# A change to a kernel

A Trainium2 kernel in Tile for eight cores. Each change is traced through the code before it is run; then its result is given, and at the end why.

## The inputs

From the reference program:

~~~python
D_MODEL = 1024
BATCH = 1
SEQ = 256
DEPTH = 2
N_MEM = 256
XA_HEADS = 4
XA_HEAD_DIM = D_MODEL // XA_HEADS
HEAD_DIM = 64
DIL_GROUPS = ((128, 1), (512, 4), (2048, 16))
N_DIL = len(DIL_GROUPS)
HEADS_PER_GROUP = 8
ATT_WIDTH = N_DIL * HEADS_PER_GROUP * HEAD_DIM
ATT_OUT = HEADS_PER_GROUP * HEAD_DIM
SSD_EXPAND = 2
SSD_INNER = SSD_EXPAND * D_MODEL
SSD_HEAD_DIM = 64
SSD_HEADS = SSD_INNER // SSD_HEAD_DIM
SSD_STATE = 128
SSD_GROUPS = 8
SSD_CONV = 4
SSD_CHUNK = 128
SSD_CONV_CH = SSD_INNER + 2 * SSD_GROUPS * SSD_STATE
N_BRANCH = 2
IN_WIDTH = 3 * ATT_WIDTH + SSD_INNER + SSD_CONV_CH + SSD_HEADS + N_BRANCH * D_MODEL
D_FF = 2816
N_SUBNORMS = 8
EPS = 1e-6
kernel_name = "hybrid_dilated_attn_ssd_macaron_trunk"
~~~

The reference program's inputs, by name, type and shape, before any split over the cores:

~~~text
x: bfloat16 [1, 256, 1024]
mem: bfloat16 [1, 256, 1024]
norm_g: bfloat16 [2, 8, 1024]
ffn1_gate: bfloat16 [2, 1024, 2816]
ffn1_up: bfloat16 [2, 1024, 2816]
ffn1_down: bfloat16 [2, 2816, 1024]
w_in: bfloat16 [2, 1024, 12832]
b_gate: bfloat16 [2, 2048]
conv_w: bfloat16 [2, 4, 4096]
conv_b: bfloat16 [2, 4096]
dt_bias: bfloat16 [2, 32]
a_log: bfloat16 [2, 32]
d_skip: bfloat16 [2, 32]
ssd_norm_g: bfloat16 [2, 2048]
w_att_out: bfloat16 [2, 512, 1024]
w_ssd_out: bfloat16 [2, 2048, 1024]
w_o: bfloat16 [2, 1024, 1024]
mem_norm_g: bfloat16 [2, 1024]
xa_wq: bfloat16 [2, 1024, 1024]
xa_wk: bfloat16 [2, 1024, 1024]
xa_wv: bfloat16 [2, 1024, 1024]
xa_wo: bfloat16 [2, 1024, 1024]
ffn2_gate: bfloat16 [2, 1024, 2816]
ffn2_up: bfloat16 [2, 1024, 2816]
ffn2_down: bfloat16 [2, 2816, 1024]
~~~

## The kernel

This version passes the check below. Parts that the changes do not touch are left out, as marked.

~~~python
import numpy as np
import ml_dtypes
import concourse.bass as bass
from concourse import mybir
F32 = mybir.dt.float32
BF = mybir.dt.bfloat16
ALU = mybir.AluOpType
ACT = mybir.ActivationFunctionType
AX = mybir.AxisListType
NEG = -1e30
GROUPS = [list(range(8))]
NLE = "natural_log_exp_and_others"
# ... lines 13 to 35 left out
def _const_table():
# ... lines 37 to 41 left out
    def add(name, a):
# ... lines 43 to 46 left out
    add("ident", (p == f))
    add("ones1024", np.full((128, 128), 1.0 / 1024))
    add("ones512", np.full((128, 128), 1.0 / 512))
    add("ones256", np.full((128, 128), 1.0 / 256))
    add("U", (p <= f))
    add("negU", -1.0 * (p <= f))
    add("SL", (p > f))
    add("NEGM", np.where(f < p, NEG, 0.0))
    def amask(q0, nk, order):
# ... lines 56 to 58 left out
        ms = [
# ... lines 60 to 63 left out
        return np.concatenate([np.where(ms[i], 0.0, NEG) for i in order], axis=1)
    add("M0", amask(0, 128, (0, 2, 1)))
    add("M1", amask(128, 256, (0, 2, 1)))
    return np.concatenate(parts, axis=1).astype(ml_dtypes.bfloat16), cols
class K:
    def __init__(self, tc, ins, outs):
# ... lines 70 to 77 left out
        self.last = None
    def act(self, out, in_, func, table=False, **kw):
        i = self.nc.scalar.activation(out, in_, func, **kw)
        if table:
            self.dep(i, self.switch)
            self.since.append(i)
        return i
    def dep(self, a, b):
        if b is None:
            return
        self.tc.add_manual_dep(
# ... lines 89 to 91 left out
            reason="activation table order",
# ... lines 93 to 100 left out
    def tt(self, out, a, b, op):
        return self.nc.vector.tensor_tensor(out, a, b, op)
    def mm(self, out, lhsT, rhs, start, stop, **kw):
        return self.nc.tensor.matmul(out, lhsT, rhs, start=start, stop=stop, **kw)
    def evac(self, out, in_, eng=None):
        if eng is None:
            eng = self.flip
            self.flip ^= 1
        if eng:
            return self.nc.scalar.copy(out, in_)
        return self.nc.vector.tensor_copy(out, in_)
    def c(self, name):
        o, n = self.cols[name]
        return self.cst[:, o : o + n]
    def psA(self, name):
        return self.pA.tile([128, 512], F32, name=name, tag="A")
    def psS(self, name):
        return self.pS.tile([128, 512], F32, name=name, tag="S")
    def warm(self, ps, n):
        w = self.c("ident").unsqueeze(1).to_broadcast([128, 4, 128])
        for _ in range(n):
            self.nc.tensor.matmul(ps[:, 0:512].rearrange("p (a b) -> p a b", a=4), self.c("ident"), w, start=True, stop=True)
    def warm_on(self, ps, x, n):
        w = x.unsqueeze(1).to_broadcast([128, 4, 128])
        for _ in range(n):
            self.nc.tensor.matmul(ps[:, 0:512].rearrange("p (a b) -> p a b", a=4), self.c("ident"), w, start=True, stop=True)
# ... lines 127 to 129 left out
    def pop(self):
        key, cost, alloc, fn, last = self.lq.pop(0)
# ... lines 132 to 142 left out
        if last:
            self.loaded.add(key)
# ... lines 145 to 159 left out
        K, F = v.shape[1], v.shape[2]
# ... lines 161 to 169 left out
    def exchange(self, out, in_, **kw):
# ... lines 171 to 174 left out
        ) as cc:
            (rv,) = cc.sems
            inc = cc.remote_dma_broadcast_einops(out, in_, remote_sem=rv, **kw)
            cc.wait_inc(rv, inc, acquire=[out])
# ... lines 179 to 182 left out
    def uk(self, uT, k):
        return uT[k // 4][:].rearrange("p r (b t) -> p r b t", t=32)[:, :, k % 4, :]
    def gather(self, out, in_):
        self.exchange(out, in_, repeat="R P F -> S P R F")
    def g(self, l, n):
        return self.G[:, l * 64 + n * 8 : l * 64 + n * 8 + 8].unsqueeze(2).to_broadcast([128, 8, 32])
    def load_params(self, pid):
# ... lines 190 to 206 left out
        for h in range(2):
            e.dma_start(
                out=self.dcol[64 * h : 64 * h + 64, :, :],
                in_=dsv[h].unsqueeze(0).to_broadcast([64, 2, 2]),
# ... lines 211 to 213 left out
        e.dma_start(out=self.dtb[:], in_=ins["dt_bias"][:, :].unsqueeze(0).to_broadcast([128, 2, 4]))
        self.al = self.cp.tile([128, 2, 4], BF, name="al")
        e.dma_start(out=self.al[:], in_=ins["a_log"][:, :].unsqueeze(0).to_broadcast([128, 2, 4]))
        self.Q = Q
    def params2(self):
        nc = self.nc
        ps = self.psS("psP")
        self.mm(ps[:, 0:64], self.Q[:], self.c("ident")[0:64, 0:64], True, True)
# ... lines 222 to 227 left out
        self.act(self.expA[:], self.al[:], ACT.Exp, table=True)
    def make_diag(self, l):
# ... lines 230 to 233 left out
        def part(lo, hi):
            for i in range(lo, hi):
                if i % 2:
                    self.nc.scalar.mul(d[:, i, :], self.c("ident"), cols[i])
                else:
                    self.nc.vector.tensor_scalar(d[:, i, :], self.c("ident"), cols[i], None, ALU.mult)
        return part
    def q_ffn(self, l, w):
# ... lines 242 to 246 left out
        src = ins[f"ffn{w}_down"][l]
        p = self.pieces(view(0), ins[f"ffn{w}_gate"][l], 2) + self.pieces(view(1), ins[f"ffn{w}_up"][l], 2)
        p += self.pieces(lambda t: down(t)[:, 0:2, :], src[0:256, :], 1)
        p.append((0.6, lambda t: self.nc.sync.dma_start(out=down(t)[0:96, 2, :], in_=src[256:352, :])))
        self.qload(f"ffn{w}_{l}", lambda: self.wp.tile([128, 8704], BF, name=f"ffn{w}_{l}", tag="ffn", bufs=2), p)
    def ffn_w(self, l, w):
        t = self.need(f"ffn{w}_{l}")
        r = {nm: t[:, 2816 * i : 2816 * i + 2816].rearrange("p (k f) -> p k f", k=8) for i, nm in enumerate(("gate", "up"))}
        r["down"] = t[:, 5632:8704].rearrange("p (k f) -> p k f", k=3)
        return r
# ... lines 257 to 296 left out
    def q_xa(self, l):
# ... lines 298 to 303 left out
        self.qload(f"xa{l}", lambda: self.wp.tile([128, 8192], BF, name=f"xa{l}", tag="ffn", bufs=2), p)
# ... lines 305 to 324 left out
    def load_xa(self, l):
        X = self.wp.tile([128, 8192], BF, name=f"xa{l}", tag="ffn", bufs=2)
# ... lines 327 to 345 left out
    def mem_norm(self):
        r = self.cp.tile([128, 1], F32, name="memr")
        self.act(r[:], self.memss[:], ACT.Ln, table=True, scale=1.0 / 1024, bias=self.eps[:])
        self.act(r[:], r[:], ACT.Exp, table=True, scale=-0.5)
        self.nc.vector.tensor_scalar(self.memh[:], self.mem[:], r[:], None, ALU.mult)
    def mem_T(self):
        mT = self.cp.tile([128, 8, 128], BF, name="memT")
        f = mT[:].rearrange("p k m -> p (k m)")
        for h in range(2):
            ps = self.psA("psmem")
            for k in range(4):
                self.mm(ps[:, k * 128 : k * 128 + 128], self.memh[:, (4 * h + k) * 128 : (4 * h + k) * 128 + 128], self.c("ident"), True, True)
            self.evac(f[:, 512 * h : 512 * h + 512], ps[:], 1)
# ... lines 359 to 371 left out
    def xa_q(self, l, ws):
        wqT = self.wk.tile([128, 2, 1024], BF, name="wqT")
        for d in range(2):
            for h in range(2):
                ps = self.psA("pswq")
                for i in range(4):
                    k = 4 * h + i
                    self.mm(ps[:, i * 128 : i * 128 + 128], ws["xa_wq"][:, k, d * 128 : d * 128 + 128], self.c("ident"), True, True)
                self.evac(wqT[:, d, 512 * h : 512 * h + 512], ps[:], 1 if l == 0 else h)
# ... lines 381 to 384 left out
    def xa_kv_ev(self, ws, which=(0, 1), veng=0):
        for i in which:
# ... lines 387 to 389 left out
            if i:
                self.evac(of, ws["pskv"][i][:, 0:256], veng)
# ... lines 392 to 394 left out
    def xa_kv_mm(self, ws, mn, which=(0, 1)):
        for i in which:
            nm = ("xa_wk", "xa_wv")[i]
            ps = self.psA("pskv") if len(which) == 2 or i == 0 else self.psS("pskv")
            for d in range(2):
                for k in range(8):
                    self.mm(ps[:, d * 128 : d * 128 + 128], ws[nm][:, k, d * 128 : d * 128 + 128], mn[:, k, :], k == 0, k == 7)
            ws.setdefault("pskv", []).append(ps)
    def xa_mm(self, l, ws):
        wqT, kT = ws["wqT"], ws["Txa_wk"]
        out = []
        for h in range(2):
            ps = self.psA("psav")
            for i in range(4):
                k = 4 * h + i
                for d in range(2):
                    self.mm(ps[:, i * 128 : i * 128 + 128], wqT[:, d, k * 128 : k * 128 + 128], kT[:, d, :], d == 0, d == 1)
            out.append(ps[:])
        ws["ps"] = out
    def xa_vo(self, l, ws, which=(0, 1)):
        out = ws["ps"]
        self.need(f"xo{l}")
        vT, wo = ws["Txa_wv"], ws["xa_wo"]
        if 0 in which:
            ws["psvo"] = self.psB("psvo")
        ps = ws["psvo"]
        for f in which:
            for d in range(2):
                self.mm(ps[:, f * 512 : f * 512 + 512], vT[:, d, :], wo[:, d, f * 512 : f * 512 + 512], d == 0, d == 1)
            out.append(ps[:, f * 512 : f * 512 + 512])
    def xa_send(self, ws, part):
        if part == 0:
            ws["mine"] = self.wk.tile([128, 4, 512], BF, name="avm")
            ws["AV"] = []
        for i in (2 * part, 2 * part + 1):
            self.evac(ws["mine"][:, i, :], ws["ps"][i], (0, 1, 1, 1)[i])
    def xa_go(self, l, ws, part, touch):
        mine = ws["mine"]
        if touch:
            self.nc.vector.tensor_copy(mine[:, part, 0:2], mine[:, part, 0:2])
        for i in range(4)[part]:
            AV = self.wp.tile([128, 8, 512], BF, name=f"AV{i}_{l}", tag=f"AV{i}", bufs=1)
            self.gather(AV[:], mine[:, i, :])
# ... lines 438 to 464 stand in the diff
        nc = self.nc
        gv = self.G[:].rearrange("p (l n b) -> p l n b", l=2, n=8)
        nc.vector.tensor_scalar(gv[:, :, 1, :], gv[:, :, 1, :], 0.5, None, ALU.mult)
        nc.vector.tensor_scalar(gv[:, :, 7, :], gv[:, :, 7, :], 0.5, None, ALU.mult)
        self.GG = self.cp.tile([128, 2, 4, 8], F32, name="GG")
        self.GC = self.cp.tile([128, 2, 4, 8], BF, name="GC")
        for l in range(2):
            post = gv[:, l, 1:8:2, :]
            self.tt(self.GG[:, l, 0:3, :], gv[:, l, 1:6:2, :], gv[:, l, 2:7:2, :], ALU.mult)
            nc.vector.scalar_tensor_tensor(self.GC[:, l], post, 1.0 / 1024, post, ALU.mult, ALU.mult)
        self.tt(self.GG[:, 0, 3, :], gv[:, 0, 7, :], gv[:, 1, 0, :], ALU.mult)
    def h_stats(self, l, pair):
        nc = self.nc
        n = 2 * pair + 1
        hsq = self.wk.tile([128, 8, 32], BF, name="hsq", bufs=1)
        self.act(hsq[:], self.h[:], ACT.Square)
        self.hg1 = self.wk.tile([128, 8, 32], F32, name="hg1", bufs=1)
        self.tt(self.hg1[:], self.h[:], self.g(l, n), ALU.mult)
        self.hg2 = self.wk.tile([128, 8, 32], F32, name="hg2", bufs=1)
        g2 = self.g(l, n + 1) if pair < 3 else self.g(l + 1, 0)
        self.tt(self.hg2[:], self.h[:], g2, ALU.mult)
        def fin():
            ps = self.psS("psa2")
            for b in range(8):
                self.mm(ps[:, 0:32], self.c("ones1024"), hsq[:, b, :], b == 0, b == 7)
            self.ha = self.wk.tile([128, 32], F32, name="ha", bufs=1)
            nc.vector.tensor_scalar(self.ha[:], ps[:, 0:32], 1e-6, None, ALU.add)
        return fin
    def res_pre(self, y, l, pair, fill=None, nwarm=4, order=(0, 1)):
        nc, wk = self.nc, self.wk
        h0 = self.h
        ysq = wk.tile([128, 8, 32], BF, name="nsq", bufs=2)
        prod = wk.tile([128, 8, 32], BF, name="nprod", bufs=1)
        for h in range(2):
            self.act(self.H(ysq, h), y[h], ACT.Square)
        for h in order:
            self.tt(self.H(prod, h), y[h], self.H(self.hg1, h), ALU.mult)
        ms = self.psS("psms")
        cb = self.psS("pscb")
        self.warm(ms, 1)
        for b in range(8):
            self.mm(ms[:, 0:32], self.c("ones1024"), ysq[:, b, :], b == 0, b == 7)
        for b in range(8):
            self.mm(cb[:, 0:32], self.GC[:, l, pair, b : b + 1].to_broadcast([128, 128]), ysq[:, b, :], b == 0, b == 7)
# ... lines 509 to 512 left out
        for h in order:
            self.tt(self.H(tg, h), y[h], self.H(self.bc(self.GG[:, l, pair, :]), h), ALU.mult)
        lnM = wk.tile([128, 32], F32, name="lnM", bufs=1)
        self.act(lnM[:], ms[:, 0:32], ACT.Ln, table=True, bias=self.eps[:])
        sM = wk.tile([128, 32], F32, name="sM", bufs=1)
        self.act(sM[:], lnM[:], ACT.Exp, table=True, scale=0.5)
        e1 = wk.tile([128, 32], F32, name="e1", bufs=1)
        nc.vector.scalar_tensor_tensor(e1[:], ms[:, 0:32], 1e-6, self.ha[:], ALU.add, ALU.mult)
        e3 = wk.tile([128, 32], F32, name="e3", bufs=1)
        self.tt(e3[:], cb[:, 32:64], sM[:], ALU.mult)
        e2 = wk.tile([128, 32], F32, name="e2", bufs=1)
        self.tt(e2[:], e1[:], cb[:, 0:32], ALU.add)
# ... lines 525 to 527 left out
        def kpart(b, n):
            self.tt(k[:, b : b + n, :], self.hg2[:, b : b + n, :], sM[:].unsqueeze(1).to_broadcast([128, n, 32]), ALU.mult)
        kpart(0, 2)
        self.tt(D[:], e3[:], e2[:], ALU.add)
# ... lines 532 to 534 left out
        for h in range(2):
            self.tt(self.H(k2, h), self.H(k, h), self.H(tg, h), ALU.add)
        lnD = wk.tile([128, 32], F32, name="lnD", bufs=1)
        self.act(lnD[:], D[:], ACT.Ln, table=True)
        q = wk.tile([128, 32], F32, name="qD", bufs=1)
        self.act(q[:], lnD[:], ACT.Exp, table=True, scale=-0.5)
        if fill:
            fill()
        self.warm(self.psA("pswm"), nwarm)
        us = []
        for h in range(2):
            u = wk.tile([128, 4, 32], BF, name=f"u{h}", bufs=2)
            self.last = self.tt(u[:], k2[:, 4 * h : 4 * h + 4, :], q[:].unsqueeze(1).to_broadcast([128, 4, 32]), ALU.mult)
            us.append(u)
        def later():
            r = wk.tile([128, 32], F32, name="nrs", bufs=2)
            self.act(r[:], lnM[:], ACT.Exp, table=True, scale=-0.5)
            t = wk.tile([128, 8, 32], F32, name="rt", bufs=1)
            for h in range(2):
                self.tt(self.H(t, h), y[h], self.H(self.g(l, 2 * pair + 1), h), ALU.mult)
            t2 = wk.tile([128, 8, 32], F32, name="rt2", bufs=1)
            self.tt(t2[:], t[:], r[:].unsqueeze(1).to_broadcast([128, 8, 32]), ALU.mult)
            hn = wk.tile([128, 8, 32], F32, name="h", bufs=2)
            self.tt(hn[:], t2[:], h0[:], ALU.add)
            self.h = hn
# ... lines 560 to 564 left out
        return us, later
    def flat(self, us):
        return us[1][:].rearrange("p b t -> p (b t)")
    def gather_u(self, us, us_load=0, gated=True):
        uT = []
        for h in range(2):
            x = self.wk.tile([128, 8, 128], BF, name=f"uT{h}", bufs=1)
            self.gather(x[:], us[h][:].rearrange("p b t -> p (b t)"))
            uT.append(x)
        if us_load:
            self.pump(us_load, self.last if gated else None)
        return uT
    def sum_recv(self, rv, nwarm=0):
        y = []
        for h in range(2):
            ps = self.psA("pssum")
            if h == 0:
                self.warm(ps, nwarm)
            for r in range(8):
                self.mm(ps[:, 0:128], self.c("ident"), rv[h][:, r, :], r == 0, r == 7)
            y.append(ps[:, 0:128].rearrange("p (b t) -> p b t", t=32))
        return y
# ... lines 587 to 602 left out
    def start2(self):
        nc, ins = self.nc, self.ins
        xt = self.xt
        ps = self.psS("psG")
        self.mm(ps[:, 0:128], self.NG[:], self.c("ident"), True, True)
# ... lines 608 to 612 left out
        uT = [self.wk.tile([128, 8, 128], BF, name=f"uT{h}", bufs=1) for h in range(2)]
        for b2 in range(4):
            ps = self.psA("psx") if b2 else self.ps0
            for j in range(2):
                b = 2 * b2 + j
                for t in range(2):
                    self.mm(ps[:, j * 256 + t * 128 : j * 256 + t * 128 + 128], xt[t][:, b * 128 : b * 128 + 128], self.c("ident"), True, True)
            for j in range(2):
# ... lines 621 to 623 left out
                if b2 % 2:
                    nc.scalar.activation(self.uk(uT, b), src, ACT.Copy, scale=gc)
                else:
                    nc.vector.tensor_scalar(self.uk(uT, b), src, gc, None, ALU.mult)
        nc.vector.scalar_tensor_tensor(xn[1][:], xt[1][:], 1.0, xt[1][:], ALU.mult, ALU.mult, accum_out=ss[:, 1:2])
        rr = self.cp.tile([128, 2], F32, name="xr")
        self.act(rr[:], ss[:], ACT.Ln, table=True, scale=1.0 / 1024, bias=self.eps[:])
        self.act(rr[:], rr[:], ACT.Exp, table=True, scale=-0.5)
# ... lines 632 to 634 left out
        self.tt(rl[:], rr[:], rh[:], ALU.subtract)
        def row():
            ps = self.psS("psrow")
            for t in range(2):
                for x in (rh, rl):
                    self.mm(ps[:, t * 128 : t * 128 + 128], x[:, t : t + 1].to_broadcast([128, 128]), self.c("ident"), x is rh, x is rl)
            row = self.wk.tile([128, 256], F32, name="xrow", tag="pt")
            nc.vector.tensor_copy(row[:], ps[:, 0:256])
            return row
        self.row = row
        return uT
    def start_h(self):
        nc = self.nc
        ps = self.psS("psh")
        for b in range(8):
            self.mm(ps[:, b * 32 : b * 32 + 32], self.x32[:, b * 128 : b * 128 + 128], self.c("ident")[0:32, 0:32], True, True)
        h = self.wk.tile([128, 8, 32], F32, name="h", bufs=2)
        nc.vector.tensor_copy(h[:], ps[:, 0:256].rearrange("p (b t) -> p b t", t=32))
        self.h = h
    def out_evac(self, send, ps, b2):
        sv = send[b2 // 2][:].rearrange("p d (b t) -> p b d t", t=32)
        self.last = self.evac(
            sv[:, 2 * (b2 % 2) : 2 * (b2 % 2) + 2, :, :],
            ps[:].rearrange("p (b d t) -> p b d t", b=2, t=32),
            b2 % 2,
        )
    def partial_out(self, name, pairs):
        send = self.halves(name + "s", "send")
        tiles = [self.psA("psd") for _ in range(4)]
        n = len(pairs)
        early = n - 1 if n > 1 else n
        recv = self.halves(name + "r", "recv")
        for half in range(2):
            for rng in ((0, early), (early, n)):
                for b2 in (2 * half, 2 * half + 1):
                    for j in range(2):
                        b = 2 * b2 + j
                        for i in range(*rng):
                            W, y = pairs[i]
                            self.mm(tiles[b2][:, j * 256 : j * 256 + 256], W[:, b * 128 : b * 128 + 128], y, i == 0 and j == 0, i == n - 1, skip_group_check=True)
                    if rng[1] == n:
# ... lines 676 to 682 stand in the diff
        if not gate_first:
            self.warm_on(pss[0], uw, 3)
        fin = later() if later else None
        def region(t, j):
            if gate_first:
                i, o = ((0, 0), (0, 1), (1, 0))[t] if j == 0 else ((2, 0), (3, 0), (1, 1))[t]
                return pss[i][:, o * 256 : o * 256 + 256]
            return pss[t][:, j * 256 : j * 256 + 256]
        def proj(t, j, ks=range(8), first=True):
            M = ms[t]
            nm = ("gate", "up")[j]
            for k in ks:
                self.mm(
                    region(t, j)[:M, :], W[nm][:, k, t * 128 : t * 128 + M], self.uk(uT, k),
                    first and k == 0, k == 7, skip_group_check=True,
                )
        if gate_first:
            for t in range(3):
                proj(t, 0)
            row = self.row()
            ss = []
            for t in range(3):
                M = ms[t]
                gs = self.wk.tile([128, 256], F32, name="gs", tag=("pt2", "tg")[t % 2])
                self.tt(gs[:M, :], region(t, 0)[:M, :], row[:M, :], ALU.mult)
                s = self.wk.tile([128, 256], F32, name=f"sf{t}", tag=("hg1", "hg2", "rt")[t])
                self.act(s[:M, :], gs[:M, :], ACT.Silu, table=True)
                ss.append(s)
            for t in range(3):
                M = ms[t]
                self.tt(ss[t][:M, :], ss[t][:M, :], row[:M, :], ALU.mult)
        for t in range(3):
            M = ms[t]
            if gate_first:
                proj(t, 1)
            elif t == 0:
                for ks in (range(4), range(4, 8)):
                    proj(t, 0, ks)
                    proj(t, 1, ks, False)
            else:
                proj(t, 0)
                if fin and t == 1:
                    fin()
                proj(t, 1)
            if gate_first:
                s = ss[t]
            else:
                s = self.wk.tile([128, 256], BF, name="sil", bufs=2)
                self.act(s[:M, :], region(t, 0)[:M, :], ACT.Silu, table=True)
            self.tt(hT[:M, t, :], s[:M, :], region(t, 1)[:M, :], ALU.mult)
            if mid:
                mid(t)
        self.set_table(NLE)
        if gate_first:
            self.mem_sq()
            self.mem_norm()
        rv = self.partial_out("f", [(W["down"][: ms[t], t, :], hT[: ms[t], t, :]) for t in range(3)])
        if type(us2) is str:
            self.pump_to(us2, self.last)
        else:
# ... lines 743 to 749 stand in the diff
        return self.sum_recv(rv, 6)
    def mixer(self, l, uT, diag, slots):
        nc = self.nc
        wk = self.wk
        PT = self.PT
        ident = self.c("ident")
        W = self.need(f"qkv{l}")
        def proj(ps, o, col, M, ks=range(8), first=True):
            for k in ks:
                self.mm(
                    ps[0:M, o : o + 256], W[:, k, col : col + M], self.uk(uT, k), first and k == 0, k == 7, skip_group_check=True
                )
        ps = self.psA("psq")
        self.warm(ps, slots.get("warm", 9))
        for ks in (range(4), range(4, 8)):
            proj(ps, 0, 1024, 128, ks)
            proj(ps, 256, 1152, 128, ks, False)
        qk = wk.tile([128, 256], BF, name="qk", bufs=1)
        nc.scalar.mul(qk[:], ps[:, 0:256], 0.125)
        kk = wk.tile([128, 256], BF, name="kk", bufs=1)
        nc.vector.tensor_copy(kk[:], ps[:, 256:512])
        slots["early"]()
        ps = self.psA("psq2")
        proj(ps, 0, 1280, 128)
        qk2 = wk.tile([64, 2, 256], BF, name="qk2", bufs=1)
        nc.scalar.mul(qk2[:, 0, :], ps[0:64, 0:256], 0.125)
        nc.vector.tensor_copy(qk2[:, 1, :], ps[64:128, 0:256])
        psv = self.psA("psv")
        for t in range(2):
            for k in range(8):
                for j in range(4):
                    self.mm(psv[32 * j : 32 * j + 32, t * 256 : t * 256 + 196], self.uk(uT, k)[:, 4 * t + j, :], W[:, k, 1408:1604], k == 0, k == 7, tile_position=(0, 32 * j))
        pv = psv[:].rearrange("p (t c) -> p t c", t=2)
        xb = wk.tile([128, 2, 4], F32, name="xb", bufs=1)
        self.tt(xb[:], pv[:, :, 192:196], self.dtb[:, l, :].unsqueeze(1).to_broadcast([128, 2, 4]), ALU.add)
        ax = wk.tile([128, 2, 4], F32, name="ax", bufs=1)
        nc.vector.scalar_tensor_tensor(ax[:], xb[:], -1.0, xb[:], ALU.mult, ALU.min)
        self.act(ax[:], ax[:], ACT.Exp, table=True)
        self.act(ax[:], ax[:], ACT.Ln, table=True, bias=1.0)
        v = wk.tile([128, 2, 192], BF, name="v", bufs=1)
        self.evac(v[:], pv[:, :, 0:192], 1)
        dt = wk.tile([128, 2, 4], F32, name="dt", bufs=1)
        nc.vector.scalar_tensor_tensor(dt[:], xb[:], 0.0, ax[:], ALU.max, ALU.add)
        a = wk.tile([128, 2, 4], F32, name="a", bufs=1)
        nc.vector.scalar_tensor_tensor(
            a[:], dt[:], -1.0, self.expA[:, l, :].unsqueeze(1).to_broadcast([128, 2, 4]), ALU.mult, ALU.mult
# ... lines 796 to 799 left out
        self.tt(alo[:], a[:], ah[:], ALU.subtract)
        ps0 = self.psS("pss0")
# ... lines 802 to 814 left out
        def xproj(t2, between=None):
            ps = self.psA("psx")
            for j in range(2):
                proj(ps, j * 256, (2 * t2 + j) * 128, 128)
# ... lines 819 to 826 left out
        for qt in (1, 0):
            init = 3e38
            for i, (p, o) in enumerate(parts[qt]):
                nm = wk.tile([128, 1], F32, name=f"nm{qt}{i}", bufs=1)
                nc.vector.tensor_tensor_reduce(p, p, self.c(f"M{qt}")[:, o : o + p.shape[1]], -1.0, init, ALU.add, ALU.min, nm[:])
                init = nm[:]
            nms[qt] = nm
        psd = self.psS("psdec")
# ... lines 835 to 839 left out
        self.act(dd[:], psd[:, 0:4], ACT.Exp, table=True)
# ... lines 841 to 844 left out
        segs = [self.psA("psseg") for _ in range(2)]
        def seg_rows(cc, first, last):
            for h in range(4):
                for x in (ah, alo):
                    self.mm(
                        segs[cc][:, h * 128 : h * 128 + 128], x[:, cc, h : h + 1].to_broadcast([128, 128]), self.c("U"),
                        first and h == 0 and x is ah, last and h == 3 and x is alo, skip_group_check=True,
                    )
        def seg_mask(cc, first, last):
            p3 = segs[cc][:].rearrange("p (h t) -> p h t", h=4)
            self.mm(p3, ident, self.c("NEGM").unsqueeze(1).to_broadcast([128, 4, 128]), first, last, skip_group_check=True)
        def seg_exp(cc):
            for h in range(4):
                self.act(L[:, cc, h, :], segs[cc][:, h * 128 : h * 128 + 128], ACT.Exp, table=True, bias=ncs[:, 4 * cc + h : 4 * cc + h + 1])
        for qt, n in ((1, 768), (0, 384)):
            P = wk.tile([128, n], BF, name=f"Pr{qt}", tag=f"Pr{qt}", bufs=1)
            dens = []
            for i, (p, o) in enumerate(parts[qt]):
                den = wk.tile([128, 1], F32, name=f"den{qt}{i}", bufs=1)
                self.act(P[:, o : o + p.shape[1]], p, ACT.Exp, table=True, scale=-1.0, bias=nms[qt][:], accum_out=den[:])
                dens.append(den)
            den = dens[0]
            if qt == 1:
                seg_rows(1, True, True)
                self.act(ecs[:].rearrange("p h t -> p (h t)"), segs[1][:], ACT.Exp, table=True)
            else:
                self.tt(den[:], den[:], dens[1][:], ALU.add)
# ... lines 872 to 874 left out
        self.evac(xpre[:, 0:2, 3:259], px[:, :].rearrange("p (j t) -> p j t", j=2), 0)
        self.tt(dd[:], dd[:], dt[:, 0, :], ALU.mult)
# ... lines 877 to 884 left out
        def ptr(qt):
            n = (384, 768)[qt]
            P = Ps[qt]
            T = wk.tile([128, n], BF, name=f"PTr{qt}", bufs=1)
            pt = self.psB("pspt") if qt else self.psS("pspt")
            for i in range(n // 128):
                self.mm(pt[:, i * 128 : i * 128 + 128], P[:, i * 128 : i * 128 + 128], ident, True, True)
# ... lines 892 to 895 left out
        self.evac(xpre[:, 2:4, 3:259], px[:, :].rearrange("p (j t) -> p j t", j=2), 1)
# ... lines 897 to 899 left out
        for t2 in range(2):
            ps = self.psA("psc")
            for j in range(2):
                t = 2 * t2 + j
                for k in range(4):
                    self.mm(ps[:, j * 256 : j * 256 + 256], diag[:, t * 4 + k, :], xpre[:, t, k : k + 256], k == 0, k == 3)
            for j in range(2):
                t = 2 * t2 + j
                self.act(xc[:, t, :], ps[:, j * 256 : j * 256 + 256], ACT.Silu, table=True, bias=PT[:, 32 + 2 * t + l : 33 + 2 * t + l])
# ... lines 909 to 911 left out
        psa = self.psS("psatt")
# ... lines 913 to 915 left out
        for jb in order:
            qt, kb, gi, pi, blk = jb
            first = jb in (jobs[0], jobs2[0])
            last = jb in (jobs[-1], jobs2[-1])
            self.mm(
                psa[64 * qt : 64 * qt + 64, 0:128], v[:, kb, gi * 64 : gi * 64 + 64],
                PTs[pi][:, blk * 128 : blk * 128 + 128], first, last, tile_position=(0, 64 * qt),
# ... lines 923 to 926 left out
        psg = self.psA("psgt")
        for j in range(2):
            proj(psg, j * 256, 768 + j * 128, 128)
        pst = self.psA("pst")
        for cc in range(2):
            for j in range(2):
                self.mm(pst[:, cc * 256 + j * 128 : cc * 256 + j * 128 + 128], xc[:, j, cc * 128 : cc * 128 + 128], ident, True, True)
        psb = self.psS("psb")
        self.mm(psb[:, 0:128], xc[:, 2, 0:128], ident, True, True)
# ... lines 936 to 939 left out
        for j in range(2):
            if j:
                nc.scalar.copy(bcb[:].rearrange("p a b -> p (a b)"), psb[:, 0:384])
            self.act(gt[:, j, :], psg[:, j * 256 : j * 256 + 256], ACT.Tanh, table=True, scale=0.5, bias=PT[:, 40 + 2 * j + l : 41 + 2 * j + l])
        xdd = wk.tile([128, 256], BF, name="xdd", bufs=1)
        self.tt(
            xdd[:].rearrange("p (h d) -> p h d", h=4),
            pst[:, 0:256].rearrange("p (h d) -> p h d", h=4),
            dd[:].unsqueeze(2).to_broadcast([128, 4, 64]),
# ... lines 949 to 951 left out
        self.tt(
            xdt[:].rearrange("p c (h d) -> p (c h) d", h=4),
            pst[:].rearrange("p (c h d) -> p (c h) d", c=2, h=4),
            dt[:].rearrange("p c h -> p (c h)").unsqueeze(2).to_broadcast([128, 8, 64]),
# ... lines 956 to 958 left out
        for cc in range(2):
            self.tt(WT[:, cc], L[:, cc], bcb[:, 1 + cc, :].unsqueeze(1).to_broadcast([128, 4, 128]), ALU.mult)
        Cd = wk.tile([128, 4, 128], BF, name="Cd", bufs=1)
        self.tt(Cd[:], ecs[:], xc[:, 3, 128:256].unsqueeze(1).to_broadcast([128, 4, 128]), ALU.mult)
        gsend = wk.tile([128, 8, 64], BF, name="gsend", bufs=1)
        nc.vector.tensor_scalar(
            gsend[:].rearrange("p d (j t) -> p j d t", j=2),
            gt[:].rearrange("p j (d t) -> p j d t", t=32),
            0.5, 0.5, ALU.mult, ALU.add,
# ... lines 968 to 970 left out
        psz = [self.psA("psz")]
        proj(psz[0], 0, 512, 128)
        pss = self.psS("pss")
# ... lines 974 to 976 left out
        psz.append(self.psA("psz"))
        proj(psz[1], 0, 640, 128)
        z = wk.tile([128, 512], BF, name="z", bufs=1)
        for j in range(2):
            self.act(z[:, j * 256 : j * 256 + 256], psz[j][:, 0:256], ACT.Silu, table=True)
        self.set_table(NLE)
        psy = [self.psA("psy") for _ in range(2)]
        for cc in range(2):
            for t in range(2):
                self.mm(psy[cc][:, t * 128 : t * 128 + 128], diag[:, 16 + t, :], xc[:, t, cc * 128 : cc * 128 + 128], t == 0, False, skip_group_check=True)
            for h in range(4):
                p0 = (h % 2) * 64
                o = psy[cc][p0 : p0 + 64, (h // 2) * 128 : (h // 2) * 128 + 128]
                self.mm(o, xdt[:, cc, h * 64 : h * 64 + 64], WT[:, cc, h, :], False, cc == 0, skip_group_check=True)
                if cc == 1:
                    self.mm(o, st[:, h * 64 : h * 64 + 64], Cd[:, h, :], False, True, skip_group_check=True)
# ... lines 993 to 995 left out
        def out_half(send, half, cc, ps, rs=None, eng=1):
            o = send[half][:].rearrange("p d (b t) -> p b d t", t=32)[:, :, cc * 4 : cc * 4 + 4, :]
            i = ps.rearrange("p (b d t) -> p b d t", b=4, t=32)
            if rs is None:
                return self.evac(o, i, eng)
            return self.tt(o, i, rs[:].rearrange("p (d t) -> p d t", t=32).unsqueeze(1).to_broadcast([128, 4, 4, 32]), ALU.mult)
        def att_out(half):
            pd = [self.psA("psd") for _ in range(2)]
            for i in range(4):
                b = half * 4 + i
                for cc in range(2):
                    p = slice(64 * cc, 64 * cc + 64)
# ... lines 1008 to 1012 left out
        for cc in range(2):
            yz = wk.tile([128, 2, 128], BF, name="yz", bufs=2)
            self.tt(yz[:], psy[cc][:, 0:256].rearrange("p (t s) -> p t s", t=2), z3[:, :, cc * 128 : cc * 128 + 128], ALU.mult)
            ysq = wk.tile([128, 2, 128], BF, name="ysq", bufs=2)
            self.tt(ysq[:], yz[:], yz[:], ALU.mult)
            yzs.append(yz)
            ysqs.append(ysq)
        def po(ps, half, cc):
            for i in range(4):
                b = half * 4 + i
# ... lines 1023 to 1027 left out
        rss = [wk.tile([128, 128], F32, name="yrs", bufs=2) for _ in range(2)]
        def norm(cc):
            psn = self.psS("psn")
            for t in range(2):
                self.mm(psn[:, 0:128], self.c("ones256"), ysqs[cc][:, t, :], t == 0, t == 1)
            self.act(rss[cc][:], psn[:, 0:128], ACT.Ln, table=True, bias=self.eps[:])
            self.act(rss[cc][:], rss[cc][:], ACT.Exp, table=True, scale=-0.5)
# ... lines 1035 to 1039 left out
        for cc in range(2):
            po(self.psS("pso")[:], 1, cc)
# ... lines 1042 to 1050 left out
        for cc in range(2):
            self.last = out_half(ssend, 1, cc, pos[2 + cc], rss[cc])
        self.a2a(srecv[1][:], ssend[1][:])
        slots["last"]()
        gv = grecv[:].rearrange("p b (j t) -> p j b t", j=2)
        wo = self.need(f"wo{l}")
        ps = self.psS("pssh")
        def w_o(m, ks, first, last):
            for k in ks:
                for j in range(4):
                    self.mm(
                        ps[32 * j : 32 * j + 32, 0:256], m[:, k, :],
                        wo[:, k, :].rearrange("p (h j f) -> p h j f", h=2, j=4)[:, :, j, :],
                        first and k == 0, last and k == 7, tile_position=(0, 32 * j),
                    )
        m = [wk.tile([128, 8, 32], BF, name=f"m{i}", bufs=1) for i in range(2)]
        def gated(half, i, nwarm=0):
            pt = self.psA("pssum")
            self.warm(pt, nwarm)
            for q in range(8):
                self.mm(pt[:, 0:128], self.c("ident"), (arecv, srecv)[i][half][:, q, :], q == 0, q == 7)
            b = slice(4 * half, 4 * half + 4)
            return self.tt(m[i][:, b, :], pt[:, 0:128].rearrange("p (b t) -> p b t", t=32), gv[:, i, b, :], ALU.mult)
        g = gated(0, 0, 5)
        if slots["us2"]:
            self.pump(slots["us2"], g)
        mg = wk.tile([128, 8, 32], BF, name="mg", bufs=1)
        def both(half):
            b = slice(4 * half, 4 * half + 4)
            self.tt(mg[:, b, :], m[0][:, b, :], m[1][:, b, :], ALU.add)
# ... lines 1081 to 1088 left out
    def unshard(self, ps, later=None):
        o = self.wk.tile([128, 256], BF, name="sho", bufs=2)
        self.evac(o[:], ps[:, 0:256], 1)
        y = []
        for h in range(2):
            pt = self.psA("pssht")
            self.mm(pt[:, 0:128], o[:, h * 128 : h * 128 + 128], self.c("ident"), True, True)
            y.append(pt[:, 0:128].rearrange("p (b t) -> p b t", t=32))
        if later:
            later()
        return y
    def cross(self, u, AV, later, us):
        nc, wk = self.nc, self.wk
        if us:
            self.pump(us, self.last)
        ps = self.psS("psxs")
        self.warm(ps, 1)
        for k in range(8):
            A = AV[k // 4][:].rearrange("p r (k m) -> p r k m", k=4)
            for j in range(4):
                self.mm(ps[32 * j : 32 * j + 32, 0:256], u[k // 4][:, k % 4, :], A[:, 2 * j : 2 * j + 2, k % 4, :], k == 0, k == 7, tile_position=(0, 32 * j))
        nm = wk.tile([128, 1], F32, name="xnm", bufs=1)
        nc.vector.tensor_reduce(nm[:], ps[:, 0:256], AX.X, ALU.max, negate=True)
        P = wk.tile([128, 256], BF, name="xP", bufs=1)
        den = wk.tile([128, 1], F32, name="xden", bufs=1)
        self.act(P[:], ps[:, 0:256], ACT.Exp, table=True, bias=nm[:], accum_out=den[:])
        nc.vector.reciprocal(den[:], den[:])
        nc.vector.tensor_scalar(P[:], P[:], den[:], None, ALU.mult)
        pt = self.psA("psxt")
        self.warm(pt, 3)
        for h in range(2):
            self.mm(pt[:, h * 128 : h * 128 + 128], P[:, h * 128 : h * 128 + 128], self.c("ident"), True, True)
        T = wk.tile([128, 256], BF, name="xT", bufs=1)
        self.evac(T[:], pt[:, 0:256], 1)
        fin = later()
        self.warm(self.psA("pswm"), 2)
        VO = [a[:].rearrange("p r (j f) -> p r j f", j=4) for a in AV[2:4]]
        ps = self.psS("pssh")
        for k in range(8):
            lhs = T[:, (k % 2) * 128 + (k // 2) * 32 : (k % 2) * 128 + (k // 2) * 32 + 32]
            for h in range(2):
                for j in range(4):
                    self.mm(ps[32 * j : 32 * j + 32, h * 128 : h * 128 + 128], lhs, VO[h][:, k, j, :], k == 0 and h == 0, k == 7, tile_position=(0, 32 * j), skip_group_check=True)
# ... lines 1132 to 1151 stand in the diff
    def run(self):
        tc, nc = self.tc, self.nc
        table, self.cols = _const_table()
        ncol = table.shape[1]
        tab = nc.inline_tensor(table, name="consts")
        self.tab, self.ncol = tab, ncol
        ET = mybir.EngineType
        with (
            tc.sbuf_pool(name="cp", bufs=1) as self.cp,
            tc.sbuf_pool(name="wp", bufs=1) as self.wp,
            tc.sbuf_pool(name="wk", bufs=1) as self.wk,
            tc.psum_pool(name="pA", bufs=4) as self.pA,
            tc.psum_pool(name="pS", bufs=2) as self.pS,
            tc.psum_pool(name="pB", bufs=1) as self.pB,
        ):
            pidg = nc.gpsimd.partition_id()
            pid = nc.sync.partition_id()
            with tc.manual_schedule(engines={ET.PE, ET.Activation, ET.DVE, ET.SP}):
                self.lq, self.tiles, self.loaded, self.gate = [], {}, set(), None
                wt = self.wk.tile([128, 512], BF, name="wt", tag="tg")
                nc.vector.memset(wt[:], 0.5)
                self.ps0 = self.psA("psx")
                for _ in range(6):
                    self.mm(self.ps0[:], wt[:, 0:128], wt[:], True, True)
                self.start()
                self.set_table(NLE)
                self.eps = self.cp.tile([128, 1], F32, name="eps")
                nc.vector.memset(self.eps[:], 1e-6)
                self.load_params(pidg)
                for nm, n in (("ones1024", 1024), ("ones512", 512), ("ones256", 256)):
                    nc.gpsimd.memset(self.c(nm), 1.0 / n)
                self.start_x32(pidg)
                self.q_ffn(0, 1)
                self.q_mem()
                self.q_xa(0)
                self.q_qkv(0, pid)
                self.qload("cst", lambda: self.cst, [(1.3, lambda t: nc.sync.dma_start(out=t[:, 512:ncol], in_=tab[:, 512:ncol]))])
                self.q_rest(0, pid)
                self.q_wo(0)
                self.q_ffn(0, 2)
                self.q_ffn(1, 1)
# ... lines 1193 to 1196 left out
                W1 = self.ffn_w(0, 1)
                uT = self.start2()
                self.set_table(SILU)
                self.pump(6.2)
                for l in range(2):
                    T = {}
                    def mid(t):
# ... lines 1204 to 1217 left out
                            self.xa_q(l, T["xa"])
                            self.pair_gains()
                            fin = self.h_stats(0, 0)
                            T["mn"] = self.mem_gain(0)
                            return fin
                        else:
                            T["xa"] = self.xa_w(1)
                            self.xa_q(l, T["xa"])
                            self.xa_kv_mm(T["xa"], T["mn"], (0,))
                            self.xa_kv_ev(T["xa"], (0,))
                            T["diag"](12, 18)
                    def early():
                        T["fin"]()
                        self.xa_send(T["xa"], 0)
                        if l:
                            self.xa_send(T["xa"], 1)
                            self.xa_go(1, T["xa"], slice(0, 4), False)
                    def late():
                        if l == 0:
                            self.xa_go(0, T["xa"], slice(0, 1), True)
                            self.xa_vo(0, T["xa"])
                            self.xa_send(T["xa"], 1)
                    y = self.ffn(uT, W1, ("qkv0", 3.5)[l], s1, l == 0, mid, *((uw, go1) if l else ()))
                    u, later = self.res_pre(y, l, 0, lambda: self.xa_kv_mm(T["xa"], T["mn"], ((0, 1), (1,))[l]), 0)
                    uT = self.gather_u(u, (19.0, 8.0)[l])
                    self.xa_kv_ev(T["xa"], ((0, 1), (1,))[l], l)
                    if l == 0:
                        self.make_diag(0)(0, 18)
                    self.xa_mm(l, T["xa"])
                    if l:
                        self.xa_vo(1, T["xa"])
                    T["fin"] = later()
                    def last():
                        if l == 0:
                            self.xa_go(0, T["xa"], slice(1, 4), True)
                    slots = {"last": last, "late": late, "early": early, "us2": (0, 8.0)[l], "warm": 0}
                    y = self.mixer(l, uT, self.diag, slots)
                    u, later = self.res_pre(y, l, 1, order=(1, 0))
                    y = self.cross(u, T["xa"]["AV"], later, (7.0, 0)[l])
                    u, later = self.res_pre(y, l, 2, order=(1, 0))
                    uT = self.gather_u(u, 9.5)
# ... lines 1259 to 1266 stand in the diff
                        uw = self.flat(u)
                        def go1(later=later):
                            fin = later()
                            self.set_table(SILU)
                            return fin
                        W1 = self.ffn_w(1, 1)
                    else:
                        self.residual(y, self.g(1, 7))
                self.finish()
def kernel(tc, ins, outs):
    K(tc, ins, outs).run()
~~~

## The check

Each version is built for the chip and then run in the instruction-level simulator with its race detector on. The run must end, and the outputs must be finite and agree with the reference within bounds. A version can fail by a data race, a semaphore race, a deadlock, NaN or inf, wrong values, a read of memory that it has not written, or a refusal by the build. The simulator fills memory that was never written with NaN and refuses most reads of bytes that still belong to an earlier tile. Tile gives a tile its slot at its first write; tiles of one tag take their slots in the order in which the code first writes them, while other ready work may be reordered; a deadlock over slots is found when the kernel is built. The race detector takes semaphore waits and drains, with what follows from them, as order. Queue order serves between TensorE's matmuls and transposes, except in the row-tile case below; on another engine it does not order a compute instruction's write after an earlier compute instruction's read, whatever the distance. It also counts as data races, when nothing orders them, two engines on one PSUM bank and 32-partition quadrant, reads included; two matmuls from different row tiles of one tiling mode into one bank and quadrant; and two Pool instructions in which different Q7 cores both read or both write the same 16 partitions, the cores being counted from each operand's start partition. A wait on an engine's compute instruction covers its earlier compute instructions. Most reads of SBUF or PSUM bytes last written under another tensor's name are refused, padding included.

## Change 1, to the kernel above

~~~diff
--- before.py
+++ after.py
@@ -438,27 +438,42 @@
             ws["AV"].append(AV)
     def H(self, t, h):
         return t[:, 4 * h : 4 * h + 4, :]
+    def h_split(self):
+        self.hs = [self.wk.tile([128, 8, 32], BF, name=f"hs{i}", bufs=1) for i in range(2)]
+        self.nc.vector.tensor_copy(self.hs[0][:], self.h[:])
+        self.tt(self.hs[1][:], self.h[:], self.hs[0][:], ALU.subtract)
+    def tok(self, ps, t, blocks, first, last):
+        for b in blocks:
+            j, half = b // 2, b % 2
+            self.mm(
+                ps[32 * j : 32 * j + 32, half * 128 : half * 128 + 128], t[:, b, :], self.c("ident"),
+                first and half == 0, last, tile_position=(0, 32 * j), skip_group_check=True,
+            )
+    def h_T(self):
+        ps = self.psS("pshT")
+        self.tok(ps, self.hs[0], range(8), True, False)
+        self.tok(ps, self.hs[1], range(8), False, True)
+        self.hT = self.wk.tile([128, 256], F32, name="hTt", bufs=1)
+        self.evac(self.hT[:], ps[:, 0:256], 1)
     def residual(self, y, g):
         wk = self.wk
-        t = wk.tile([128, 8, 32], F32, name="rt", bufs=1)
+        t = wk.tile([128, 8, 32], BF, name="rtb", bufs=1)
         sq = wk.tile([128, 8, 32], BF, name="nsq", bufs=2)
         for h in range(2):
             self.act(self.H(sq, h), y[h], ACT.Square)
             self.tt(self.H(t, h), y[h], self.H(g, h), ALU.mult)
         ms = self.psS("psms")
-        self.warm(ms, 1)
-        for b in range(8):
-            self.mm(ms[:, 0:32], self.c("ones1024"), sq[:, b, :], b == 0, b == 7)
-        ln = wk.tile([128, 32], F32, name="lnM", bufs=1)
-        self.act(ln[:], ms[:, 0:32], ACT.Ln, table=True, bias=self.eps[:])
-        r = wk.tile([128, 32], F32, name="nrs", bufs=2)
+        ps = self.psA("psfin")
+        for h in range(2):
+            for b in range(4 * h, 4 * h + 4):
+                self.mm(ms[:, 0:1], sq[:, b, :].unsqueeze(1).to_broadcast([128, 4, 32]), self.c("ones1024")[:, 0:1], b == 0, b == 7)
+            self.tok(ps, t, range(4 * h, 4 * h + 4), True, True)
+        ln = wk.tile([128, 1], F32, name="lnF", bufs=1)
+        self.act(ln[:], ms[:, 0:1], ACT.Ln, table=True, bias=self.eps[:])
+        r = wk.tile([128, 1], F32, name="rF", bufs=1)
         self.act(r[:], ln[:], ACT.Exp, table=True, scale=-0.5)
-        t2 = wk.tile([128, 8, 32], F32, name="rt2", bufs=1)
-        self.tt(t2[:], t[:], r[:].unsqueeze(1).to_broadcast([128, 8, 32]), ALU.mult)
-        hn = wk.tile([128, 8, 32], BF, name="hb", bufs=1)
-        for h in range(2):
-            self.tt(self.H(hn, h), self.H(t2, h), self.H(self.h, h), ALU.add)
-        self.h = hn
+        self.o = wk.tile([128, 256], BF, name="fino", bufs=1)
+        self.nc.vector.scalar_tensor_tensor(self.o[:], ps[:, 0:256], r[:], self.hT[:], ALU.mult, ALU.add)
     def bc(self, v):
         return v.unsqueeze(2).to_broadcast([128, 8, 32])
     def pair_gains(self):
@@ -676,7 +691,7 @@
                         self.out_evac(send, tiles[b2], b2)
             self.a2a(recv[half][:], send[half][:])
         return recv
-    def ffn(self, uT, W, us2, slot=None, gate_first=False, mid=None, uw=None, later=None):
+    def ffn(self, uT, W, us2, slot=None, gate_first=False, mid=None, uw=None, later=None, nslot=1):
         hT = self.wk.tile([128, 3, 256], BF, name="hT", tag="Pr1", bufs=1)
         ms = [128, 128, 96]
         pss = [self.psA("psg") for _ in range(4 if gate_first else 3)]
@@ -743,7 +758,7 @@
             self.pump(us2, self.last)
         if slot:
             fin = slot()
-            y = self.sum_recv(rv, 1)
+            y = self.sum_recv(rv, nslot)
             if fin:
                 fin()
             return y
@@ -1132,20 +1147,11 @@
         return self.unshard(ps, fin)
     def finish(self):
         nc = self.nc
-        hb = self.h
         dst = self.outs[0][0].rearrange("(r t) (j f) -> j t r f", t=32, j=4)
-        ps = [self.psA("psfin") for _ in range(2)]
-        o = self.wk.tile([128, 256], BF, name="fino", bufs=1)
         fr = [self.wp.tile([128, 8, 256], BF, name=f"fin{j}", tag=f"AV{j}", bufs=1) for j in range(4)]
-        for b in range(8):
-            j, half = b // 2, b % 2
-            self.mm(ps[j // 2][32 * j : 32 * j + 32, half * 128 : half * 128 + 128], hb[:, b, :], self.c("ident"), True, True, tile_position=(0, 32 * j))
-        for h in range(2):
-            p = slice(64 * h, 64 * h + 64)
-            self.evac(o[p, :], ps[h][p, 0:256], 1 - h)
-            for j in (2 * h, 2 * h + 1):
-                q = slice(32 * j, 32 * j + 32)
-                self.gather(fr[j][q, :, :], o[q, :])
+        for j in range(4):
+            q = slice(32 * j, 32 * j + 32)
+            self.gather(fr[j][q, :, :], self.o[q, :])
         for j in range(4):
             e = nc.sync if j % 2 == 0 else nc.scalar
             e.dma_start(out=dst[j], in_=fr[j][32 * j : 32 * j + 32, :, :])
@@ -1259,8 +1265,10 @@
                     def go(later=later):
                         fin = later()
                         self.set_table(SILU)
+                        if l:
+                            self.h_split()
                         return fin
-                    y = self.ffn(uT, self.ffn_w(l, 2), 3.5, uw=self.flat(u), later=go)
+                    y = self.ffn(uT, self.ffn_w(l, 2), 3.5, self.h_T if l else None, uw=self.flat(u), later=go, nslot=4)
                     if l == 0:
                         u, later = self.res_pre(y, 0, 3)
                         uT = self.gather_u(u, 8.0)
~~~

### Trace

**Step 1. The hunks in order.**
- `h_split`: adds `hs0`, `hs1`, BF `[128,8,32]`, in `wk`, written by VectorE.
- `tok`: adds matmuls with `tile_position=(0, 32 * j)` into 32 partitions × 128 columns.
- `h_T`: adds one tile of tag S (`pshT`) and the F32 tile `hTt` `[128,256]`.
- `residual`: `rt`/`rt2`/`hb` give way to `rtb` (BF), `lnF`, `rF` `[128,1]`, `psfin` (tag A) and `fino`. The sum of squares becomes one PSUM column and `warm(ms, 1)` goes.
- `ffn`: parameter `nslot=1`, passed to `sum_recv`.
- `finish`: the transposes and evacuations go, and the gathers read `self.o`.
- `run`: `go` calls `h_split` when `l` is 1, and the second ffn gets `h_T` as its slot with `nslot=4`.

**Step 2. Call order and names.** Does `self.hs` exist before `h_T`, and `self.hT` before `residual`? In `ffn`, `fin = later() if later else None` runs `go`, which calls the residual's `later()` (setting `self.h = hn`), then `h_split`. After `partial_out` and the pump, `slot()` is `h_T`. `residual(y, self.g(1,7))` follows, then `finish` reads `self.o`. For l=0 the slot is `None`, so `return self.sum_recv(rv, 6)` is kept. For `s1` the default `nslot=1` equals the old constant. `h_T` returns `None`, so `if fin:` skips. The closure `go` reads `l` within its own iteration. All names are set in time.

**Step 3. Layout and written-bits in `tok`.** First call: b=0 gives j=0, half=0, output `ps[0:32, 0:128]`, start True. b=1 gives columns 128–255 of the same quadrant with start False. b=4 gives j=2, `ps[64:96, 0:128]`, start True. b=7 gives j=3, half=1, `ps[96:128, 128:256]`, start False.

Does the half=1 matmul add to stale data? On PSUM, the Trainium skill states that a first matmul clears the bits of the whole 2 KiB bank over the quadrants it writes, and that a later unflagged write overwrites where the bit is clear. In each quadrant half 0 issues directly before half 1, and half 0 sets only its own 128 columns. So half 1 overwrites.

In `h_T`, the `hs1` pass has `first=False` throughout, so all 16 matmuls after `hs0`'s eight starts are handled without another clear: the count is 8 + 8 = 16 matmuls in all, with starts only at the four half-0 blocks of `hs0`. Each region therefore holds hs0 + hs1.

In `residual`, `tok(..., range(4 * h, 4 * h + 4), True, True)` covers quadrants 0,1 and then 2,3. No quadrant is started twice. `cross` uses the same start pattern with `k == 0 and h == 0`.

**Step 4. Row tiles and concurrent TensorE writes.** Could column-tiled matmuls collide? Every position is `(0, 32j)` with K=128, hence one row tile; queue order serves. The `ms` matmuls between the two `tok` calls go to tag S, another bank from `psfin`.

**Step 5. The new mean.** `ms[:, 0:1]` has as stationary `sq[:, b, :].unsqueeze(1).to_broadcast([128, 4, 32])`, giving 4·32 = 128 columns, with moving `ones1024[:, 0:1]`, N=1. Output partition 32c+t gets the sum over p of sq[p,b,t]/1024; eight values of b accumulate with start at b=0 and stop at b=7. Token t's mean thus appears at all four partitions 32j+t, exactly the rows of `psfin`.

Is a two-dimensional stationary pattern accepted? Printed stationary operands have a single free dimension, some with step 0 (`x[:, cc, h : h + 1].to_broadcast([128, 128])`). Multi-dimensional broadcasts are printed only as moving operands. The SBUF page of the Trainium skill describes an operand as a start address with step/count pairs for later dims, a 4-D layout, which admits a step-0 dim of 4 over a step-1 dim of 32. Partition comes from dim 0 alone. No printed rule refuses it; it remains the least precedented operand.

**Step 6. Removed warm.** Did `warm(ms, 1)` initialise anything? Only column 0 of `ms` is read now, and b=0 starts over all 128 partitions. Nothing unwritten is read.

**Step 7. Final combination.** `scalar_tensor_tensor(self.o[:], ps[:, 0:256], r[:], self.hT[:], mult, add)` has one PSUM tensor, one F32 `[128,1]` scalar and one SBUF tensor, all from partition 0. VectorE may take one tensor from PSUM, so it is legal. `psfin` has all 4 quadrants × 256 columns written; `hTt` is fully written by the ScalarE copy of `ps[:, 0:256]`. The output is t·r + h, as before, with r applied per token after the transpose.

**Step 8. Precision.** Does BF on `rtb` or h hurt? h is kept as two BF parts, about 16 bits, summed in F32. `rtb` loses about 2^-9 of one branch term, while the output was already rounded to BF in `hb`. The extra error is of the order of the output rounding. `tt(..., subtract)` into BF has the printed form of `rl` and `alo`.

**Step 9. PSUM slots.** Tag A has four slots: four `psd` tiles are freed by `out_evac`; then `pssum`, `pssum`, `psfin` are first written in that order. `y` holds two, so `psfin` takes a third, with no waiting cycle. Tag S has two: `psa2` is read by VectorE in `fin` at t=1, then `pshT`, freed by the ScalarE copy, then `psms`. `hs0`/`hs1` are written earlier on VectorE, so the TensorE wait in `h_T` does not depend on anything behind it.

**Step 10. Engine pairs on y's bank.** ScalarE's `Square` and VectorE's multiply both read `y[h]`; Tile orders different engines on a bank, and those two reads are unchanged in kind. The VectorE read of `psfin` waits for the last `tok`.

**Step 11. Exchanges and slots.** Does a peer write `fin{j}` while its AV slot is being read? The old order gated the gathers by `o`, which came from the summed receives. The new `o` depends on `psfin`, which depends on both halves of `y`, so no gather starts with less behind it. `o` row 32j+t, column half·128+f is the old layout, and `dst` is unchanged. Gathers still issue j=0..3.

**Step 12. Space.** Added: 512+512+1024 bytes plus two small columns; `rtb` replaces `hb` at 512. Roughly 2 KiB of growth; the total cannot be formed from the printed lines.

**Step 13. Table.** The final Ln and Exp are `table=True` after `set_table(NLE)` in `ffn`; `Square` keeps its place. Closed.

**Step 14. Weighing.** No fault is found. The riskiest new access is the broadcast stationary operand of step 5, supported by the multi-dimensional operand encoding and its count of exactly 128; second is the half=1 start-less write, closed by `first and half == 0` issuing just before it in each quadrant. The forecast is that the version should pass, with a build refusal as the leading alternative.

Verdict before the run: it passes the check (chance of passing: 80 in 100).

### Result

The version was refused by the build.

~~~text
AssertionError: matmul: the stationary operand (lhsT) lowers to [[256, 128], [0, 4], [1, 32]], which must be a [K, M] pattern with exactly one free dimension (got 3 dims including the partition dim); slice or rearrange lhsT so its free dims merge (the compiler back end: "RHS AP can only have one free dimension")
~~~

## Trying a fix

The message is complete. Its pattern [[256, 128], [0, 4], [1, 32]] is 128 partitions with a row of 256 elements (8·32, the tile `nsq`), then a step-0 dimension of 4 and a run of 32. That is `sq[:, b, :].unsqueeze(1).to_broadcast([128, 4, 32])` in `residual`, added by the change as a stationary operand. The steps 0 and 1 cannot merge, and a stationary operand may have one free dimension only. Step 5 named this operand as the riskiest but let it pass. The repair must still put each token's mean at partitions 32j+t for all four j. Four matmuls per b, each with the plain 32-column `sq[:, b, :]` into `ms[32 * j : 32 * j + 32, 0:1]`, do so without a replicated tile. `tok` passes the plain slice `t[:, b, :]`; the multi-dimensional broadcasts in `warm`, `warm_on` and `seg_mask` are moving operands, so no other printed place needs mending.

~~~diff
--- before.py
+++ after.py
@@ -467,5 +467,6 @@
         for h in range(2):
             for b in range(4 * h, 4 * h + 4):
-                self.mm(ms[:, 0:1], sq[:, b, :].unsqueeze(1).to_broadcast([128, 4, 32]), self.c("ones1024")[:, 0:1], b == 0, b == 7)
+                for j in range(4):
+                    self.mm(ms[32 * j : 32 * j + 32, 0:1], sq[:, b, :], self.c("ones1024")[:, 0:1], b == 0, b == 7, tile_position=(0, 32 * j))
             self.tok(ps, t, range(4 * h, 4 * h + 4), True, True)
         ln = wk.tile([128, 1], F32, name="lnF", bufs=1)
~~~

Each stationary operand is now [128, 32] with one free dimension. Each quadrant gets its own start at b=0 and stop at b=7, the pattern that `cross` uses for `psxs`; all 32 matmuls share one row tile, so queue order serves. All 128 partitions of the column are written before `Ln`. The build stopped before later checks, so the SBUF growth of about 2 KiB and the new `h_T` path remain the main risks. Chance of passing: 86 in 100.

The patched version passed the check.

The run confirms that the build accepts the plain `sq[:, b, :]` operand and that the means at partitions 32j+t are right within the bounds; the patched version was not run on a chip. It also clears `h_T` and the growth of about 2 KiB, which the forecast held as risks. The patch cures the fault for the check. It adds 24 matmuls and gives up no other part of the change.

## Why change 1 failed

The rule comes from the build's message: the stationary operand of a matmul may have one free dimension after merging. A right column count, 4·32 = 128, does not help. Before the change the mean had the whole `self.c("ones1024")` as its stationary operand, one run of 128 columns, and `sq[:, b, :]` only as the moving one, so the rule was met.

On a chip. The build refuses this version, so no program exists and nothing reaches a chip.

The trace in hindsight. Step 5 went wrong. It asked whether a two-dimensional stationary pattern is accepted, and answered from "a 4-D layout, which admits a step-0 dim of 4 over a step-1 dim of 32". That took the general layout of an operand for the limit on the stationary side of a matmul. The step also noted the telling fact: broadcasts of several dims are printed "only as moving operands".

The printed code pointed the same way. `warm` broadcasts to `[128, 4, 128]` on the moving side, while the stationary broadcasts, such as `x[:, cc, h : h + 1].to_broadcast([128, 128])`, have one free dim. Where 32 columns serve four quadrants, as in `cross`, the code loops over j. This precedent hinted at the limit but did not state it.

Step 3 miscounts in passing: "`hs0`'s eight starts" should be four, as the same sentence ends by saying. Nor do "all 16 matmuls" come after them: 16 is the total of both passes, and only the eight of `hs1` follow `hs0`. Step 6 leans on the refused matmul for its 128 partitions; in the patched version the four quadrants together cover them. Step 9 puts a `psa2` before `pshT` without printed support: whether `go` returns a `fin` at l=1 lies in left-out lines, and `h_stats` for pair 3 there would index `self.g(2, 0)`, past the two layers of `G`; the slot count does not need that tile. Step 14 did rank this operand as the riskiest, but it called it supported on step 5's mistaken ground. Step 5 itself called it only the least precedented, so the section on the fix names the wrong step where it credits step 5 with that ranking.

To carry over. When a change gives a matmul without a DoubleRow `perf_mode` a new stationary operand, write out its step and count pairs: after merging, exactly one free dim must remain, and a step-0 dim over a step-1 dim does not merge. A pattern of several dims printed on the moving side is no evidence for the stationary side.
